# A change to a kernel

A Trainium2 kernel in Tile. Each change is traced through the code before it is run; then its result is given, and at the end why.

## The inputs

From the reference program:

~~~python
D_MODEL = 1024
BATCH = 1
SEQ = 256
DEPTH = 2
CHUNK = 64
MEM_LEN = 256
QBLOCK = 128
EPS = 1e-6
DIFF_HEADS = 4
DIFF_DK = 64
DIFF_DV = 2 * DIFF_DK
DIFF_SCALE = DIFF_DK ** -0.5
MLA_HEADS = 4
MLA_NOPE = 128
MLA_ROPE = 64
MLA_DV = 128
MLA_Q_LORA = 256
MLA_KV_LORA = 128
MLA_SCALE = (MLA_NOPE + MLA_ROPE) ** -0.5
ROPE_BASE = 10000.0
EVEN_SPLITS = (DIFF_HEADS * 2 * DIFF_DK, DIFF_HEADS * 2 * DIFF_DK, DIFF_HEADS * DIFF_DV, MLA_Q_LORA, MLA_KV_LORA, MLA_ROPE)
EVEN_IN = sum(EVEN_SPLITS)
EVEN_MIX = DIFF_HEADS * DIFF_DV + MLA_HEADS * MLA_DV
SB_HEADS = 16
SB_DH = 64
SB_WIDTH = SB_HEADS * SB_DH
SB_SCALE = SB_DH ** -0.5
XA_HEADS = 4
XA_DH = D_MODEL // XA_HEADS
D_FF = 4 * D_MODEL
N_EVEN = (DEPTH + 1) // 2
N_ODD = DEPTH // 2
kernel_name = 'chunk_causal_hybrid_diff_mla_stickbreak'
_drawn_inputs = setup_inputs
def setup_inputs(seed: int = 0) -> dict:
    key = jax.random.key(seed)
    ks = iter(jax.random.split(key, 40))
    def nrm(shape, scale):
        return jax.random.normal(next(ks), shape, jnp.float32) * scale
    def gain(shape):
        return 1.0 + nrm(shape, 0.02)
    L, E, O, D = DEPTH, N_EVEN, N_ODD, D_MODEL
    return {
        'x': nrm((BATCH, SEQ, D), 1.0),
        'mem': nrm((BATCH, MEM_LEN, D), 1.0),
        'ev_norm': gain((E, D)),
        'ev_w_in': nrm((E, D, EVEN_IN), D ** -0.5),
        'diff_lq1': nrm((E, DIFF_DK), 0.1),
        'diff_lk1': nrm((E, DIFF_DK), 0.1),
        'diff_lq2': nrm((E, DIFF_DK), 0.1),
        'diff_lk2': nrm((E, DIFF_DK), 0.1),
        'diff_subln': gain((E, DIFF_DV)),
        'mla_g_cq': gain((E, MLA_Q_LORA)),
        'mla_w_uq': nrm((E, MLA_Q_LORA, MLA_HEADS * (MLA_NOPE + MLA_ROPE)), MLA_Q_LORA ** -0.5),
        'mla_g_ckv': gain((E, MLA_KV_LORA)),
        'mla_w_ukv': nrm((E, MLA_KV_LORA, MLA_HEADS * (MLA_NOPE + MLA_DV)), MLA_KV_LORA ** -0.5),
        'ev_w_out': nrm((E, EVEN_MIX, D), EVEN_MIX ** -0.5),
        'od_norm': gain((O, D)),
        'sb_w_in': nrm((O, D, 3 * SB_WIDTH), D ** -0.5),
        'sb_w_out': nrm((O, SB_WIDTH, D), SB_WIDTH ** -0.5),
        'xa_norm': gain((L, D)),
        'xa_mem_norm': gain((L, D)),
        'xa_wq': nrm((L, D, D), D ** -0.5),
        'xa_wkv': nrm((L, D, 2 * D), D ** -0.5),
        'xa_wo': nrm((L, D, D), D ** -0.5),
        'mlp_norm': gain((L, D)),
        'mlp_w1': nrm((L, D, D_FF), D ** -0.5),
        'mlp_w2': nrm((L, D_FF, D), D_FF ** -0.5),
        'final_norm': gain((D,)),
    }
def setup_inputs(seed=0):
    import zlib
    import numpy as np
    out = dict(_drawn_inputs(seed))
    spreads = {}
    factors = {'ev_norm': 2.723,
     'diff_lk1': 3.028,
     'diff_lq2': 3.193,
     'diff_subln': 4.658,
     'mla_g_cq': 8.0,
     'mla_g_ckv': 8.0,
     'od_norm': 6.231,
     'xa_norm': 8.0,
     'xa_mem_norm': 8.0,
     'final_norm': 2.793}
    for name, (base, spread) in spreads.items():
        noise = np.random.default_rng([zlib.crc32(name.encode()), seed]).standard_normal(out[name].shape)
        drawn = base * np.exp(spread * noise) if base else spread * noise
        out[name] = __import__('jax').numpy.asarray(drawn.astype(out[name].dtype))
    for name, factor in factors.items():
        out[name] = (out[name] * factor).astype(out[name].dtype)
    return out
~~~

## The kernel

This version passes the check below.

~~~python
from contextlib import ExitStack
import numpy as np
import concourse.bass as bass
import concourse.tile as tile
from concourse import mybir
from concourse._compat import with_exitstack
F32 = mybir.dt.float32
F32R = mybir.dt.float32r
AF = mybir.ActivationFunctionType
ALU = mybir.AluOpType
AX = mybir.AxisListType
P = 128
T = 256
D = 1024
KT = D // P
EPS = 1e-6
NEG = -1.0e30
LAMBDA_INIT = 0.8 - 0.6
MLA_SCALE = 192.0 ** -0.5
C_ID, C_PERM, C_ONE = 0, 128, 256
C_COS, C_SIN = 384, 640
C_ALIBI = 896
C_MLA = 1920
C_SB = 2176
C_SCAN = 2304
C_END = 2688
G_EV, G_XA, G_MLP, G_OD, G_FIN, G_MEM = 0, (8, 32), (16, 40), 24, 48, (56, 64)
G_SUB, G_CQ, G_CKV = 72, 73, 75
G_END = 76
class Split:
    def __init__(self, kb):
        self.hi = kb.act.tile([P, KT, T], F32R, name="act_hi", tag="act")
        self.lo = kb.act.tile([P, KT, T], F32R, name="act_lo", tag="act")
class Norm(Split):
    def __init__(self, kb, gain, sums=True):
        super().__init__(kb)
        self.kb, self.gain, self.sums, self.acc = kb, gain, sums, None
    def part(self, src, kt):
        nc = self.kb.nc
        g = self.kb.gains[:, self.gain + kt:self.gain + kt + 1]
        nc.scalar.activation(out=self.hi[:, kt, :], in_=src, func=AF.Copy, scale=g)
        nc.vector.scalar_tensor_tensor(out=self.lo[:, kt, :], in0=src, scalar=g,
                                       in1=self.hi[:, kt, :].bitcast(F32),
                                       op0=ALU.mult, op1=ALU.subtract)
        if self.sums:
            self.square(src)
    def square(self, src):
        kb = self.kb
        nc = kb.nc
        sq = kb.t1("sq")
        nc.scalar.activation(out=sq, in_=src, func=AF.Square)
        if self.acc is None:
            self.acc = sq
        else:
            nc.gpsimd.tensor_tensor(out=self.acc, in0=self.acc, in1=sq, op=ALU.add)
    def finish(self, nat=True, out=None):
        return self.kb.rsqrt_mean([self.acc], D, nat=nat, out=out)
class Final:
    def __init__(self, kb):
        self.kb = kb
        self.y = kb.act.tile([P, KT, T], F32, name="y", tag="act")
        self.sqs = []
    def part(self, src, kt):
        kb = self.kb
        nc = kb.nc
        sq = kb.t1("sqf")
        nc.scalar.activation(out=sq, in_=src, func=AF.Square)
        nc.scalar.activation(out=self.y[:, kt, :], in_=src, func=AF.Copy,
                             scale=kb.gains[:, G_FIN + kt:G_FIN + kt + 1])
        if kt == 0:
            self.acc = sq
        elif kt < KT - 2:
            nc.vector.tensor_tensor(out=self.acc, in0=self.acc, in1=sq, op=ALU.add)
        else:
            if kt == KT - 2:
                self.ps = kb.ps("sm")
                nc.tensor.matmul(self.ps[:, 0:T], lhsT=kb.ones, rhs=self.acc, start=True, stop=False)
            nc.tensor.matmul(self.ps[:, 0:T], lhsT=kb.ones, rhs=sq, start=False, stop=kt == KT - 1)
class Builder:
    def __init__(self, ctx, tc, aps, out):
        self.tc, self.nc, self.aps, self.out = tc, tc.nc, aps, out
        pool = lambda name, bufs, **kw: ctx.enter_context(tc.tile_pool(name=name, bufs=bufs, **kw))
        self.const = pool("const", 1)
        self.raw = pool("raw", 4)
        self.whp = pool("whp", 4)
        self.wlp = pool("wlp", 4)
        self.act = pool("act", 10)
        self.k1 = pool("k1", 10)
        self.k2 = pool("k2", 10)
        self.k4 = pool("k4", 5)
        self.rt = pool("rt", 3)
        self.tiny = pool("tiny", 16)
        self.psum = pool("psum", 1, space=bass.MemoryType.PSUM)
        self.banks = dict(mm=3, sc=2, tr=1, po=1, sm=1)
    def t1(self, name):
        return self.k1.tile([P, T], F32, name=name, tag="k1")
    def t2(self, name, dt=F32):
        return self.k2.tile([P, 2, T], dt, name=name, tag="k2")
    def tn(self, name):
        return self.tiny.tile([P, 8], F32, name=name, tag="tiny")
    def ps(self, tag):
        return self.psum.tile([P, 512], F32, name="ps_" + tag, tag=tag, bufs=self.banks[tag])
    def ps2(self, tag):
        return self.ps(tag).rearrange("p (a b) -> p a b", a=2)
    def unit(self, name, i, width=1024):
        return self.unit_split(self.unit_load(name, i, width), 2)
    def unit_load(self, name, i, width=1024, parts=1):
        raw = self.raw.tile([P, 1024], F32, name="raw", tag="raw")[:, :width]
        w = width // parts
        for c in range(0, width, w):
            self.nc.sync.dma_start(out=raw[:, c:c + w], in_=self.aps[name][i][:, c:c + w])
        return raw
    def unit_split(self, raw, parts=1):
        nc = self.nc
        width = raw.shape[-1]
        wh = self.whp.tile([P, 1024], F32R, name="wh", tag="wh")[:, :width]
        wl = self.wlp.tile([P, 1024], F32R, name="wl", tag="wl")[:, :width]
        w = width // parts
        for c in range(0, width, w):
            s = slice(c, c + w)
            nc.scalar.copy(out=wh[:, s], in_=raw[:, s])
            nc.vector.tensor_tensor(out=wl[:, s], in0=raw[:, s], in1=wh[:, s].bitcast(F32),
                                    op=ALU.subtract)
        return wh, wl
    def passes(self, out, pairs, start=True, stop=True, **kw):
        n = len(pairs)
        for i, ((lh, ll), (rh, rl)) in enumerate(pairs):
            mm = self.nc.tensor.matmul
            mm(out, lhsT=lh, rhs=rh, start=start and i == 0, stop=False, **kw)
            mm(out, lhsT=lh, rhs=rl, start=False, stop=False, **kw)
            mm(out, lhsT=ll, rhs=rh, start=False, stop=stop and i == n - 1, **kw)
    def split_into(self, hi, lo, src):
        self.nc.scalar.copy(out=hi, in_=src)
        self.nc.vector.tensor_tensor(out=lo, in0=src, in1=hi.bitcast(F32), op=ALU.subtract)
    def rsqrt_mean(self, accs, n, w=T, nat=True, out=None):
        ps = self.ps("sm")
        for i, a in enumerate(accs):
            self.nc.tensor.matmul(ps[:, 0:w], lhsT=self.ones, rhs=a, start=i == 0,
                                  stop=i == len(accs) - 1)
        return self.rsqrt_of(ps, n, w, nat, out)
    def rsqrt_of(self, ps, n, w=T, nat=False, out=None):
        nc = self.nc
        if out is not None:
            r = out
        elif w == T:
            r = self.rt.tile([P, 258], F32, name="r", tag="rt")
        else:
            r = self.k2.tile([P, 512], F32, name="r", tag="k2")
        ms = self.k2.tile([P, 512], F32, name="ms", tag="k2")[:, :w]
        y = self.k2.tile([P, 512], F32, name="y", tag="k2")[:, :w]
        nc.scalar.activation(out=y, in_=ps[:, 0:w], func=AF.Ln, scale=1.0 / n, bias=self.eps)
        nc.vector.tensor_scalar(out=ms, in0=ps[:, 0:w], scalar1=1.0 / n, scalar2=EPS,
                                op0=ALU.mult, op1=ALU.add)
        nc.scalar.activation(out=y, in_=y, func=AF.Exp, scale=-0.5)
        nc.vector.tensor_tensor(out=ms, in0=ms, in1=y, op=ALU.mult)
        nc.vector.scalar_tensor_tensor(out=ms, in0=ms, scalar=-0.5, in1=y, op0=ALU.mult, op1=ALU.mult)
        nc.vector.scalar_tensor_tensor(out=r[:, 0:w], in0=ms, scalar=1.5, in1=y, op0=ALU.add,
                                       op1=ALU.mult)
        if nat:
            pt = self.ps("sm")
            for tt in range(2):
                nc.tensor.transpose(out=pt[:, tt * P:(tt + 1) * P], in_=r[:, tt * P:(tt + 1) * P],
                                    identity=self.ident)
            nc.vector.tensor_copy(out=r[:, T:T + 2], in_=pt[:, 0:T:P])
        return r
    def bc2(self, r):
        return r[:, None, 0:T].broadcast_to([P, 2, T])
    def proj_t(self, units, n, ps, i):
        wh, wl = units
        self.passes(ps[:, i, :], [((wh[:, kt * P:(kt + 1) * P], wl[:, kt * P:(kt + 1) * P]),
                                   (n.hi[:, kt, :], n.lo[:, kt, :])) for kt in range(KT)])
    def proj_pair(self, name, i, n):
        ps = self.ps2("mm")
        for k in range(2):
            self.proj_t(self.unit(name, i + k), n, ps, k)
        return ps
    def proj_nat(self, name, i, n):
        ps = self.ps2("mm")
        halves = [self.unit(name, i), self.unit(name, i + 1)]
        for tt in range(2):
            pairs = []
            for kt in range(KT):
                wh, wl = halves[kt // 4]
                s = slice((kt % 4) * T, (kt % 4 + 1) * T)
                ts = slice(tt * P, (tt + 1) * P)
                pairs.append(((n.hi[:, kt, ts], n.lo[:, kt, ts]), (wh[:, s], wl[:, s])))
            self.passes(ps[:, tt, :], pairs)
        return ps
    def evac_nat(self, dst, ps, r):
        for tt in range(2):
            self.nc.scalar.activation(out=dst[:, tt, :], in_=ps[:, tt, :], func=AF.Copy,
                                      scale=r[:, T + tt:T + tt + 1])
    def out_proj(self, name, o, nxt):
        for nt in range(KT):
            u = self.unit(name, nt)
            ps = self.ps2("mm")
            self.proj_t(u, o, ps, 0)
            h = self.hT[:, nt, :]
            self.nc.vector.tensor_tensor(out=h, in0=ps[:, 0, :], in1=h, op=ALU.add)
            nxt.part(h, nt)
    def mem_start(self, l):
        raws = []
        for i in range(2):
            m = self.raw.tile([P, 1024], F32, name="raw", tag="raw")
            self.nc.sync.dma_start(out=m, in_=self.aps["memT"][i])
            raws.append(m)
        n = self.mem_norm[l] = Norm(self, G_MEM[l], sums=l == 0)
        for kt in range(KT):
            n.part(raws[kt // 4][:, (kt % 4) * T:(kt % 4 + 1) * T], kt)
        if l == 0:
            self.rm = self.const.tile([P, 258], F32, name="rm")
            n.finish(out=self.rm)
        self.kT[l] = self.act.tile([P, KT, T], F32, name="kT", tag="act")
        self.vN[l] = self.act.tile([P, 2, D], F32, name="vN", tag="act")
        self.kv_todo[l] = list(range(8))
    def fill(self, l, count):
        nc = self.nc
        for _ in range(count):
            if not self.kv_todo[l]:
                return
            i = self.kv_todo[l].pop(0)
            n = self.mem_norm[l]
            if i < 4:
                ps = self.proj_pair("xkv%d" % l, 2 * i, n)
                nc.vector.tensor_tensor(out=self.kT[l][:, 2 * i:2 * i + 2, :], in0=ps,
                                        in1=self.bc2(self.rm), op=ALU.mult)
            else:
                ps = self.proj_nat("xkv%d" % l, 2 * i, n)
                c = (i - 4) * T
                self.evac_nat(self.vN[l][:, :, c:c + T], ps, self.rm)
    def transposes(self, p2):
        nc = self.nc
        pT = self.k4.tile([P, 2, 384], F32, name="pT", tag="k4")
        for hh in range(2):
            ps = self.ps("tr")
            for b in range(3):
                nc.tensor.transpose(out=ps[:, b * P:(b + 1) * P], in_=p2[:, hh, b * P:(b + 1) * P],
                                    identity=self.ident)
            nc.scalar.copy(out=pT[:, hh, :], in_=ps[:, 0:384])
        return pT
    def pv(self, out, pT, v0, v1):
        nc = self.nc
        nc.tensor.matmul(out, lhsT=v0, rhs=pT[:, 0:T], start=True, stop=False)
        nc.tensor.matmul(out[:, P:T], lhsT=v1, rhs=pT[:, T:384], start=False, stop=True)
    def softmax_rows(self, ps, tabs, scale, normalise):
        nc = self.nc
        lg = self.k4.tile([P, 2, 384], F32, name="lg", tag="k4")
        mx, nm, sums, inv = self.tn("mx"), self.tn("nm"), self.tn("sums"), self.tn("inv")
        seg = ((0, 128), (128, 384))
        for hh in range(2):
            for tt, (a, b) in enumerate(seg):
                nc.vector.tensor_tensor_reduce(out=lg[:, hh, a:b], in0=ps[hh][:, a:b],
                                               in1=tabs[hh][:, 256 - (b - a):256], scale=1.0,
                                               scalar=-3.0e38, op0=ALU.add, op1=ALU.max,
                                               accum_out=mx[:, 2 * hh + tt:2 * hh + tt + 1])
        nc.vector.tensor_scalar(out=nm[:, 0:4], in0=mx[:, 0:4], scalar1=-scale, scalar2=None,
                                op0=ALU.mult)
        for hh in range(2):
            for tt, (a, b) in enumerate(seg):
                c = 2 * hh + tt
                nc.scalar.activation(out=lg[:, hh, a:b], in_=lg[:, hh, a:b], func=AF.Exp,
                                     bias=nm[:, c:c + 1], scale=scale,
                                     accum_out=sums[:, c:c + 1])
        nc.vector.reciprocal(out=inv[:, 0:4], in_=sums[:, 0:4])
        if normalise:
            for hh in range(2):
                for tt, (a, b) in enumerate(seg):
                    c = 2 * hh + tt
                    nc.vector.tensor_scalar(out=lg[:, hh, a:b], in0=lg[:, hh, a:b],
                                            scalar1=inv[:, c:c + 1], scalar2=None, op0=ALU.mult)
        return lg, inv
    def scores(self, parts):
        ps = self.ps("sc")
        n = len(parts)
        for tt, (a, b, s) in enumerate(((0, 128, 128), (128, 384, 256))):
            for i, (q, k) in enumerate(parts):
                self.nc.tensor.matmul(ps[:, a:b], lhsT=q[:, tt * P:(tt + 1) * P], rhs=k[:, 0:s],
                                      start=i == 0, stop=i == n - 1)
        return ps
    def rope(self, dst, x, w):
        nc = self.nc
        ps = self.ps2("sm")
        nc.tensor.matmul(ps[:, 0:w, :], lhsT=self.perm, rhs=x[:, 0:w, :], start=True, stop=True)
        z = self.t2("rope_z")
        cos = self.cos[:, None, :].broadcast_to([P, w, T])
        sin = self.sin[:, None, :].broadcast_to([P, w, T])
        nc.vector.tensor_tensor(out=z[:, 0:w, :], in0=ps[:, 0:w, :], in1=sin, op=ALU.mult)
        nc.vector.tensor_tensor(out=x[:, 0:w, :], in0=x[:, 0:w, :], in1=cos, op=ALU.mult)
        for rows in dst:
            rs = slice(*rows[0])
            nc.vector.tensor_tensor(out=rows[1], in0=x[rs, 0:w, :], in1=z[rs, 0:w, :], op=ALU.add)
    def mixer0(self, n, nxt, first):
        nc = self.nc
        r = n.finish()
        ps_cq = self.ps2("mm")
        for i in range(2):
            self.proj_t(first[i], n, ps_cq, i)
        ps_kv = self.proj_pair("w_in0", 2, n)
        cq = self.t2("cq")
        nc.vector.tensor_tensor(out=cq, in0=ps_cq, in1=self.bc2(r), op=ALU.mult)
        ckr = self.t2("ckr")
        nc.vector.tensor_tensor(out=ckr, in0=ps_kv, in1=self.bc2(r), op=ALU.mult)
        def latent(x, w, gain):
            hi, lo = self.t2("lat_hi", F32R), self.t2("lat_lo", F32R)
            sq = self.t2("lat_sq")
            nc.scalar.activation(out=sq[:, 0:w, :], in_=x[:, 0:w, :], func=AF.Square)
            for i in range(w):
                g = self.gains[:, gain + i:gain + i + 1]
                nc.scalar.activation(out=hi[:, i, :], in_=x[:, i, :], func=AF.Copy, scale=g)
                nc.vector.scalar_tensor_tensor(out=lo[:, i, :], in0=x[:, i, :], scalar=g,
                                               in1=hi[:, i, :].bitcast(F32),
                                               op0=ALU.mult, op1=ALU.subtract)
            return hi, lo, self.rsqrt_mean([sq[:, i, :] for i in range(w)], P * w, nat=w == 1)
        ch, cl, r_ckv = latent(ckr, 1, G_CKV)
        qh, ql, r_cq = latent(cq, 2, G_CQ)
        def diff_proj(pr):
            ps = self.proj_nat("w_in0", 4 + 6 * pr, n)
            av = self.t2("av")
            self.evac_nat(av, ps, r)
            ps = self.proj_pair("w_in0", 6 + 6 * pr, n)
            q = self.t2("dq")
            nc.vector.scalar_tensor_tensor(out=q, in0=ps, scalar=0.125, in1=self.bc2(r),
                                           op0=ALU.mult, op1=ALU.mult)
            ps = self.proj_pair("w_in0", 8 + 6 * pr, n)
            k = self.t2("dk")
            nc.vector.tensor_tensor(out=k, in0=ps, in1=self.bc2(r), op=ALU.mult)
            return q, k, av
        d0 = diff_proj(0)
        self.late_constants()
        uh, ul = self.unit("w_ukv", 0)
        qk = self.act.tile([P, KT, T], F32, name="mla_qk", tag="act")
        qn, kn = qk[:, 0:4, :], qk[:, 4:8, :]
        qv = self.act.tile([P, KT, T], F32, name="mla_qv", tag="act")
        qr, vb = qv[:, 0:4, :], qv[:, 4:8, :].rearrange("p (a b) c -> p a (b c)", a=2)
        for pr in range(2):
            ps = self.ps2("mm")
            for i in range(2):
                s = slice((2 * pr + i) * P, (2 * pr + i + 1) * P)
                self.passes(ps[:, i, :], [((uh[:, s], ul[:, s]), (ch[:, 0, :], cl[:, 0, :]))])
            nc.vector.tensor_tensor(out=kn[:, 2 * pr:2 * pr + 2, :], in0=ps, in1=self.bc2(r_ckv),
                                    op=ALU.mult)
        for tt in range(2):
            ps = self.ps("mm")
            ts = slice(tt * P, (tt + 1) * P)
            self.passes(ps, [((ch[:, 0, ts], cl[:, 0, ts]), (uh[:, 512:1024], ul[:, 512:1024]))])
            nc.scalar.activation(out=vb[:, tt, :], in_=ps, func=AF.Copy,
                                 scale=r_ckv[:, T + tt:T + tt + 1])
        uh, ul = self.unit("w_uqn", 0)
        for pr in range(2):
            ps = self.ps2("mm")
            for i in range(2):
                pairs = []
                for k in range(2):
                    s = slice(k * 512 + (2 * pr + i) * P, k * 512 + (2 * pr + i + 1) * P)
                    pairs.append(((uh[:, s], ul[:, s]), (qh[:, k, :], ql[:, k, :])))
                self.passes(ps[:, i, :], pairs)
            nc.vector.tensor_tensor(out=qn[:, 2 * pr:2 * pr + 2, :], in0=ps, in1=self.bc2(r_cq),
                                    op=ALU.mult)
        uh, ul = self.unit("w_uqr", 0, 512)
        ps = self.ps2("mm")
        for i in range(2):
            pairs = []
            for k in range(2):
                s = slice(k * 256 + i * P, k * 256 + (i + 1) * P)
                pairs.append(((uh[:, s], ul[:, s]), (qh[:, k, :], ql[:, k, :])))
            self.passes(ps[:, i, :], pairs)
        qx = self.t2("qx")
        nc.vector.tensor_tensor(out=qx, in0=ps, in1=self.bc2(r_cq), op=ALU.mult)
        nc.gpsimd.memset(qr, 0.0)
        self.rope([((0, 64), qr[0:64, 0::2, :]), ((64, 128), qr[64:128, 1::2, :])], qx, 2)
        kr = self.t1("kr")
        self.rope([((0, 128), kr[:, None, :])], ckr[:, 1:2, :], 1)
        d1 = diff_proj(1)
        self.mem_start(0)
        o_all = Split(self)
        oh, ol = o_all.hi, o_all.lo
        def mla_pair(pr):
            ps = [self.scores([(qn[:, h, :], kn[:, h, :]), (qr[:, h, :], kr)])
                  for h in (2 * pr, 2 * pr + 1)]
            p2, _ = self.softmax_rows(ps, (self.mla_mask, self.mla_mask), MLA_SCALE, True)
            pT = self.transposes(p2)
            po = self.ps2("po")
            for hh in range(2):
                c = slice((2 * pr + hh) * P, (2 * pr + hh + 1) * P)
                self.pv(po[:, hh, :], pT[:, hh, :], vb[:, 0, c], vb[:, 1, c])
            k = 4 + 2 * pr
            self.split_into(oh[:, k:k + 2, :], ol[:, k:k + 2, :], po)
        def diff_pair(pr, q, k, av):
            pd = self.k4.tile([P, 2, 384], F32, name="pd", tag="k4")
            for hd in range(2):
                h = 2 * pr + hd
                ps = [self.scores([(q[rs, hd, :], k[rs, hd, :])])
                      for rs in (slice(0, 64), slice(64, 128))]
                tab = self.alibi[:, h * T:(h + 1) * T]
                e, inv = self.softmax_rows(ps, (tab, tab), 1.0, False)
                c2 = self.tn("c2")
                nc.vector.tensor_scalar(out=c2[:, 0:2], in0=inv[:, 2:4], scalar1=self.neglam,
                                        scalar2=None, op0=ALU.mult)
                for tt, (a, b) in enumerate(((0, 128), (128, 384))):
                    nc.vector.tensor_scalar(out=e[:, 1, a:b], in0=e[:, 1, a:b],
                                            scalar1=c2[:, tt:tt + 1], scalar2=None, op0=ALU.mult)
                    nc.vector.scalar_tensor_tensor(out=pd[:, hd, a:b], in0=e[:, 0, a:b],
                                                   scalar=inv[:, tt:tt + 1], in1=e[:, 1, a:b],
                                                   op0=ALU.mult, op1=ALU.add)
            pT = self.transposes(pd)
            po = self.ps2("po")
            for hd in range(2):
                c = slice(hd * P, (hd + 1) * P)
                self.pv(po[:, hd, :], pT[:, hd, :], av[:, 0, c], av[:, 1, c])
            o = self.t2("do")
            nc.scalar.copy(out=o, in_=po)
            sq = self.t2("dsq")
            nc.scalar.activation(out=sq, in_=po, func=AF.Square)
            rs = self.rsqrt_mean([sq.rearrange("p a b -> p (a b)")], P, w=512, nat=False)
            nc.vector.scalar_tensor_tensor(out=o, in0=o, scalar=self.gsub,
                                           in1=rs.rearrange("p (a b) -> p a b", a=2),
                                           op0=ALU.mult, op1=ALU.mult)
            self.split_into(oh[:, 2 * pr:2 * pr + 2, :], ol[:, 2 * pr:2 * pr + 2, :], o)
        diff_pair(0, *d0)
        mla_pair(0)
        diff_pair(1, *d1)
        mla_pair(1)
        self.fill(0, 8)
        self.out_proj("w_out0", o_all, nxt)
    def mixer1(self, n, nxt):
        nc = self.nc
        o = Split(self)
        r = None
        for g in range(4):
            if r is None:
                r = n.finish()
            ps = self.proj_pair("w_in1", 6 * g, n)
            q = self.t2("sq_q")
            nc.vector.tensor_tensor(out=q, in0=ps, in1=self.bc2(r), op=ALU.mult)
            ps = self.proj_pair("w_in1", 6 * g + 2, n)
            k = self.t2("sq_k")
            nc.vector.tensor_tensor(out=k, in0=ps, in1=self.bc2(r), op=ALU.mult)
            ps = self.proj_nat("w_in1", 6 * g + 4, n)
            v = self.t2("sq_v")
            self.evac_nat(v, ps, r)
            for pp in range(2):
                ps = [self.ps("sc") for _ in range(2)]
                for tt, (a, b, s) in enumerate(((0, 128, 128), (128, 384, 256))):
                    for hh in range(2):
                        rs = slice(64 * hh, 64 * hh + 64)
                        nc.tensor.matmul(ps[hh][:, a:b], lhsT=q[rs, pp, tt * P:(tt + 1) * P],
                                         rhs=k[rs, pp, 0:s], start=True, stop=True)
                beta = self.k4.tile([P, 2, 384], F32, name="beta", tag="k4")
                keep = self.k4.tile([P, 2, 384], F32, name="keep", tag="k4")
                sfx = self.k4.tile([P, 2, 384], F32, name="sfx", tag="k4")
                for hh in range(2):
                    z, bt, kp, c = ps[hh][:, 0:384], beta[:, hh, :], keep[:, hh, :], sfx[:, hh, :]
                    diag = z.rearrange("p (b c) -> p b c", b=3)[:, 0::2, :]
                    nc.vector.tensor_tensor(out=diag, in0=diag, op=ALU.add,
                                            in1=self.sb_mask[:, None, :].broadcast_to([P, 2, P]))
                    nc.scalar.activation(out=kp, in_=z, func=AF.Sigmoid, scale=-0.125)
                    nc.scalar.activation(out=bt, in_=z, func=AF.Sigmoid, scale=0.125)
                    nc.vector.tensor_tensor_scan(out=c[:, ::-1], data0=kp[:, ::-1], data1=self.scan1,
                                                 initial=1.0, op0=ALU.mult, op1=ALU.add)
                    for a, b in ((0, 127), (128, 383)):
                        nc.vector.tensor_tensor(out=bt[:, a:b], in0=bt[:, a:b], in1=c[:, a + 1:b + 1],
                                                op=ALU.mult)
                        nc.gpsimd.memset(bt[:, b:b + 1], 0.0)
                pT = self.transposes(beta)
                po = self.ps("po")[:, 0:T]
                for blk, (a, b, t0) in enumerate(((0, 256, 0), (256, 384, 128))):
                    for hh in range(2):
                        rs = slice(64 * hh, 64 * hh + 64)
                        cs = slice((2 * pp + hh) * 64, (2 * pp + hh) * 64 + 64)
                        nc.tensor.matmul(po[rs, t0:T], lhsT=v[:, blk, cs], rhs=pT[:, hh, a:b],
                                         start=blk == 0, stop=blk == 1)
                kt = 2 * g + pp
                self.split_into(o.hi[:, kt, :], o.lo[:, kt, :], po)
        self.tc.keep_in_program_order(
            nc.scalar.preload_act_table_set("natural_log_exp_and_others"))
        self.fill(1, 2)
        self.out_proj("w_out1", o, nxt)
    def cross(self, l, n, nxt):
        nc = self.nc
        o = Split(self)
        kT, vN = self.kT[l], self.vN[l]
        sc = self.tn("sc")
        r = n.finish()
        nc.vector.tensor_scalar(out=sc[:, 0:2], in0=r[:, T:T + 2], scalar1=1.0 / 16.0, scalar2=None,
                                op0=ALU.mult)
        for pr in range(2):
            ps = []
            for hh in range(2):
                h = 2 * pr + hh
                pq = self.proj_pair("wq%d" % l, 2 * h, n)
                q = self.t2("xq")
                nc.scalar.copy(out=q, in_=pq)
                z = self.ps2("sc")
                for tt in range(2):
                    for i in range(2):
                        nc.tensor.matmul(z[:, tt, :], lhsT=q[:, i, tt * P:(tt + 1) * P],
                                         rhs=kT[:, 2 * h + i, :], start=i == 0, stop=i == 1)
                ps.append(z)
            self.fill(1, 2 if l == 0 else 1)
            pT = self.k4.tile([P, 2, 2, T], F32, name="xpT", tag="k4")
            for hh in range(2):
                z = ps[hh]
                nm, sums, inv = self.tn("nm"), self.tn("sums"), self.tn("inv")
                nc.vector.tensor_reduce(out=nm[:, 0:2], in_=z, axis=AX.X, op=ALU.max, negate=True)
                nc.vector.tensor_tensor(out=nm[:, 0:2], in0=nm[:, 0:2], in1=sc[:, 0:2], op=ALU.mult)
                e = self.t2("xe")
                for tt in range(2):
                    nc.scalar.activation(out=e[:, tt, :], in_=z[:, tt, :], func=AF.Exp,
                                         bias=nm[:, tt:tt + 1], scale=sc[:, tt:tt + 1],
                                         accum_out=sums[:, tt:tt + 1])
                nc.vector.reciprocal(out=inv[:, 0:2], in_=sums[:, 0:2])
                for tt in range(2):
                    nc.vector.tensor_scalar(out=e[:, tt, :], in0=e[:, tt, :],
                                            scalar1=inv[:, tt:tt + 1], scalar2=None, op0=ALU.mult)
                pst = self.ps2("tr")
                for mb in range(2):
                    for tt in range(2):
                        nc.tensor.transpose(out=pst[:, mb, tt * P:(tt + 1) * P],
                                            in_=e[:, tt, mb * P:(mb + 1) * P], identity=self.ident)
                nc.scalar.copy(out=pT[:, hh], in_=pst)
            for hh in range(2):
                h = 2 * pr + hh
                po = self.ps2("po")
                for i in range(2):
                    c = slice(h * T + i * P, h * T + (i + 1) * P)
                    for mb in range(2):
                        nc.tensor.matmul(po[:, i, :], lhsT=vN[:, mb, c], rhs=pT[:, hh, mb, :],
                                         start=mb == 0, stop=mb == 1)
                self.split_into(o.hi[:, 2 * h:2 * h + 2, :], o.lo[:, 2 * h:2 * h + 2, :], po)
        self.out_proj("wo%d" % l, o, nxt)
    def mlp(self, l, n, nxt):
        nc = self.nc
        accs = None
        fs = []
        TAIL = 2
        def w2_part(j, u, nts):
            wh, wl = u
            fh, fl = fs[j // 2]
            i = j % 2
            for nt in nts:
                s = slice(nt * P, (nt + 1) * P)
                out = accs[nt // 2][:, nt % 2, :]
                self.passes(out, [((wh[:, s], wl[:, s]), (fh[:, i, :], fl[:, i, :]))],
                            start=j == 0 and nt % 2 == 0, stop=j == 31, skip_group_check=True)
        r = None
        tail = []
        for j in range(17):
            if j < 16:
                if r is None:
                    r = n.finish(nat=False)
                ps = self.proj_pair("w1_%d" % l, 2 * j, n)
                m = self.t2("m")
                nc.vector.scalar_tensor_tensor(out=m, in0=ps, scalar=0.0, in1=self.bc2(r),
                                               op0=ALU.max, op1=ALU.mult)
                fh, fl = self.t2("fh", F32R), self.t2("fl", F32R)
                nc.scalar.activation(out=fh, in_=m, func=AF.Square)
                nc.vector.tensor_tensor(out=m, in0=m, in1=m, op=ALU.mult)
                nc.vector.tensor_tensor(out=fl, in0=m, in1=fh.bitcast(F32), op=ALU.subtract)
                fs.append((fh, fl))
            if j == 0:
                continue
            if accs is None:
                accs = [self.ps2(tag) for tag in ("sc", "sc", "tr", "po")]
            for k in (2 * j - 2, 2 * j - 1):
                u = self.unit("w2_%d" % l, k)
                if k < 32 - TAIL:
                    w2_part(k, u, range(8))
                else:
                    tail.append((k, u))
        for pr in range(4):
            for k, u in tail:
                w2_part(k, u, (2 * pr, 2 * pr + 1))
            for i in range(2):
                h = self.hT[:, 2 * pr + i, :]
                nc.vector.tensor_tensor(out=h, in0=accs[pr][:, i, :], in1=h,
                                        op=ALU.add)
                nxt.part(h, 2 * pr + i)
    def late_constants(self):
        nc = self.nc
        self.load_c(C_COS, C_END)
        lqk = self.const.tile([P, 4, 64], F32, name="lqk")
        nc.sync.dma_start(out=lqk, in_=self.aps["lam"])
        lam = self.const.tile([P, 4], F32, name="lam")
        prod = self.t1("prod")[:, 0:P].rearrange("p (a b) -> p a b", a=2)
        nc.vector.tensor_tensor(out=prod, in0=lqk[:, 0::2, :], in1=lqk[:, 1::2, :], op=ALU.mult)
        nc.vector.tensor_reduce(out=lam[:, 0:2], in_=prod, axis=AX.X, op=ALU.add)
        nc.scalar.activation(out=lam[:, 0:2], in_=lam[:, 0:2], func=AF.Exp)
        nc.vector.tensor_tensor(out=lam[:, 2:3], in0=lam[:, 0:1], in1=lam[:, 1:2], op=ALU.subtract)
        nc.vector.tensor_scalar(out=lam[:, 2:3], in0=lam[:, 2:3], scalar1=LAMBDA_INIT, scalar2=-1.0,
                                op0=ALU.add, op1=ALU.mult)
        self.neglam = lam[:, 2:3]
        gsub = self.const.tile([P, 1], F32, name="gsub")
        nc.vector.tensor_scalar(out=gsub, in0=self.gains[:, G_SUB:G_SUB + 1],
                                scalar1=1.0 - LAMBDA_INIT, scalar2=None, op0=ALU.mult)
        self.gsub = gsub
    def build(self):
        nc = self.nc
        self.kT, self.vN, self.kv_todo, self.mem_norm = {}, {}, {}, {}
        self.hT = self.const.tile([P, KT, T], F32, name="hT")
        self.gains = self.const.tile([P, G_END], F32, name="gains")
        nc.scalar.preload_act_table_set("natural_log_exp_and_others")
        self.eps = self.const.tile([P, 1], F32, name="eps")
        nc.vector.memset(self.eps, EPS)
        nc.sync.dma_start(out=self.gains, in_=self.aps["gains"])
        load_x = lambda i: nc.sync.dma_start(out=self.hT[:, 2 * i:2 * i + 2, :], in_=self.aps["xT"][i])
        cst = self.const.tile([P, C_END], F32, name="cst")
        load_c = lambda a, b: nc.sync.dma_start(out=cst[:, a:b], in_=self.aps["cst"][:, a:b])
        col = lambda a, w: cst[:, a:a + w]
        self.ident, self.perm, self.ones = col(C_ID, P), col(C_PERM, P), col(C_ONE, P)
        self.cos, self.sin = col(C_COS, T), col(C_SIN, T)
        self.alibi, self.mla_mask = col(C_ALIBI, 4 * T), col(C_MLA, T)
        self.sb_mask, self.scan1 = col(C_SB, P), col(C_SCAN, 384)
        load_x(0)
        w0 = self.unit_load("w_in0", 0, 1024, 2)
        load_x(1)
        load_x(2)
        load_x(3)
        w1 = self.unit_load("w_in0", 1)
        self.load_c = load_c
        load_c(0, C_COS)
        n = Norm(self, G_EV, sums=False)
        first = []
        for kt in range(KT):
            h = self.hT[:, kt, :]
            n.part(h, kt)
            sq = self.t1("sq")
            nc.gpsimd.tensor_tensor(out=sq, in0=h, in1=h, op=ALU.mult)
            if kt == 0:
                n.acc = sq
            else:
                nc.gpsimd.tensor_tensor(out=n.acc, in0=n.acc, in1=sq, op=ALU.add)
            if kt == 1:
                first.append(self.unit_split(w0, 2))
        first.append(self.unit_split(w1))
        xa = Norm(self, G_XA[0])
        self.mixer0(n, xa, first)
        self.mem_start(1)
        ml = Norm(self, G_MLP[0])
        self.cross(0, xa, ml)
        od = Norm(self, G_OD)
        self.mlp(0, ml, od)
        xa = Norm(self, G_XA[1])
        self.mixer1(od, xa)
        ml = Norm(self, G_MLP[1])
        self.cross(1, xa, ml)
        fin = Final(self)
        self.mlp(1, ml, fin)
        r = self.rsqrt_of(fin.ps, D)
        ov = self.out.rearrange("(k p) t -> p k t", p=P)
        rb = r[:, None, 0:T].broadcast_to([P, 2, T])
        for i, (eng, dma) in enumerate(((nc.vector, nc.sync), (nc.vector, nc.scalar),
                                        (nc.vector, nc.sync), (nc.gpsimd, nc.scalar))):
            y = fin.y[:, 2 * i:2 * i + 2, :]
            eng.tensor_tensor(out=y, in0=y, in1=rb, op=ALU.mult)
            dma.dma_start(out=ov[:, 2 * i:2 * i + 2, :], in_=y)
@with_exitstack
def trunk_kernel(ctx: ExitStack, tc: tile.TileContext, aps, out):
    Builder(ctx, tc, aps, out).build()
def _kt_by_cols(w, cols):
    k, n = w.shape
    a = w.reshape(k // P, P, n // cols, cols).transpose(2, 1, 0, 3)
    return np.ascontiguousarray(a).reshape(n // cols, P, (k // P) * cols)
def _t_units(w):
    return _kt_by_cols(w, P)
def _nat_units(w):
    n = w.shape[1]
    a = w.reshape(2, 4, P, n // T, T).transpose(3, 0, 2, 1, 4)
    return np.ascontiguousarray(a).reshape(n // T * 2, P, 1024)
def _row_units(w):
    return np.ascontiguousarray(w).reshape(w.shape[0] // P, P, w.shape[1])
def _constants():
    c = np.zeros((P, C_END), np.float32)
    i = np.arange(P)
    c[i, C_ID + i] = 1.0
    swap = (i // 64) * 64 + (i % 64 + 32) % 64
    c[swap, C_PERM + i] = 1.0
    c[:, C_ONE:C_ONE + P] = 1.0
    inv = np.float32(10000.0) ** (-np.arange(32, dtype=np.float32) / np.float32(32))
    ang = np.arange(T, dtype=np.float32)[None, :] * inv[:, None]
    cos, sin = np.cos(ang), np.sin(ang)
    c[:, C_COS:C_COS + T] = np.concatenate([cos, cos, cos, cos], 0)
    c[:, C_SIN:C_SIN + T] = np.concatenate([-sin, sin, -sin, sin], 0)
    t = np.arange(P, 2 * P)[:, None]
    s = np.arange(T)[None, :]
    hidden = (s // 64) > (t // 64)
    for h in range(4):
        slope = np.float32(2.0 ** (-2.0 * (h + 1)))
        c[:, C_ALIBI + h * T:C_ALIBI + (h + 1) * T] = np.where(
            hidden, np.float32(NEG), -slope * np.abs(t - s).astype(np.float32))
    c[:, C_MLA:C_MLA + T] = np.where(hidden, np.float32(NEG), np.float32(0))
    d = np.arange(P)
    sb = np.where(d[None, :] >= d[:, None], np.float32(NEG), np.float32(0))
    sb[:, P - 1] = -NEG
    c[:, C_SB:C_SB + P] = sb
    last = np.zeros(384, np.float32)
    last[[127, 383]] = 1.0
    c[:, C_SCAN:C_SCAN + 384] = last[::-1]
    return c
def _layout(x, mem, ev_norm, ev_w_in, diff_lq1, diff_lk1, diff_lq2, diff_lk2, diff_subln, mla_g_cq,
            mla_w_uq, mla_g_ckv, mla_w_ukv, ev_w_out, od_norm, sb_w_in, sb_w_out, xa_norm,
            xa_mem_norm, xa_wq, xa_wkv, xa_wo, mlp_norm, mlp_w1, mlp_w2, final_norm):
    a = {}
    a["xT"] = np.ascontiguousarray(
        x[0].T.reshape(4, 2, P, T).transpose(0, 2, 1, 3)).reshape(4, P, 2, T)
    a["memT"] = np.ascontiguousarray(
        mem[0].T.reshape(2, 4, P, T).transpose(0, 2, 1, 3)).reshape(2, P, 1024)
    cols = [ev_norm[0], xa_norm[0], mlp_norm[0], od_norm[0], xa_norm[1], mlp_norm[1], final_norm,
            xa_mem_norm[0], xa_mem_norm[1], diff_subln[0], mla_g_cq[0], mla_g_ckv[0]]
    a["gains"] = np.ascontiguousarray(np.concatenate([c.reshape(-1, P) for c in cols], 0).T)
    a["cst"] = _constants()
    a["lam"] = np.ascontiguousarray(np.broadcast_to(
        np.stack([diff_lq1[0], diff_lk1[0], diff_lq2[0], diff_lk2[0]])[None], (P, 4, 64)))
    w = ev_w_in[0]
    aq, ak, av = w[:, 0:512], w[:, 512:1024], w[:, 1024:1536]
    cq, ckv, kr = w[:, 1536:1792], w[:, 1792:1920], w[:, 1920:1984]
    parts = [_t_units(cq), _t_units(ckv), _t_units(np.concatenate([kr, kr], 1))]
    for pr in range(2):
        s = slice(pr * T, (pr + 1) * T)
        parts += [_nat_units(av[:, s]), _t_units(aq[:, s]), _t_units(ak[:, s])]
    a["w_in0"] = np.concatenate(parts, 0)
    uq = mla_w_uq[0].reshape(256, 4, 192)
    a["w_uqn"] = _kt_by_cols(uq[:, :, :128].reshape(256, 512), 512)
    a["w_uqr"] = _kt_by_cols(uq[:, :, 128:].reshape(256, 256), 256)
    ukv = mla_w_ukv[0].reshape(P, 4, 256)
    a["w_ukv"] = np.concatenate([ukv[:, :, :128].reshape(P, 512),
                                 ukv[:, :, 128:].reshape(P, 512)], 1)[None]
    a["w_out0"] = _t_units(ev_w_out[0])
    w = sb_w_in[0]
    parts = []
    for g in range(4):
        s = slice(g * T, (g + 1) * T)
        parts += [_t_units(w[:, 0:1024][:, s]), _t_units(w[:, 1024:2048][:, s]),
                  _nat_units(w[:, 2048:3072][:, s])]
    a["w_in1"] = np.concatenate(parts, 0)
    a["w_out1"] = _t_units(sb_w_out[0])
    for l in range(2):
        a["wq%d" % l] = _t_units(xa_wq[l])
        a["xkv%d" % l] = np.concatenate([_t_units(xa_wkv[l][:, :D]), _nat_units(xa_wkv[l][:, D:])], 0)
        a["wo%d" % l] = _t_units(xa_wo[l])
        a["w1_%d" % l] = _t_units(mlp_w1[l])
        a["w2_%d" % l] = _row_units(mlp_w2[l])
    return {k: np.ascontiguousarray(v) for k, v in a.items()}
def kernel(**inputs):
    import concourse.bacc as bacc
    from concourse.bass_utils import run_bass_kernel_spmd
    host = _layout(**{k: np.asarray(v) for k, v in inputs.items()})
    nc = bacc.Bacc("TRN2", target_bir_lowering=False, num_devices=1)
    arrays, aps = {}, {}
    for name, a in host.items():
        arrays["in_" + name] = a
        aps[name] = nc.dram_tensor("in_" + name, a.shape, mybir.dt.from_np(a.dtype),
                                   kind="ExternalInput").ap()
    out = nc.dram_tensor("out_T", (D, T), F32, kind="ExternalOutput").ap()
    with tile.TileContext(nc, schedule_with_timeline_sim=True) as tc:
        trunk_kernel(tc, aps, out)
    r = run_bass_kernel_spmd(nc, [arrays], core_ids=[0])
    return np.ascontiguousarray(r.results[0]["out_T"].T)[None]
~~~

## The check

Each version is built for the chip and then run in the instruction-level simulator with its race detector on. The run must end, and the outputs must be finite and agree with the reference within bounds. A version can fail by a data race, a semaphore race, a deadlock, NaN or inf, wrong values, a read of memory that it has not written, or a refusal by the build. The simulator fills memory that was never written with NaN and refuses most reads of bytes that still belong to an earlier tile. Tile gives a tile its slot at its first write; tiles of one tag take their slots in the order in which the code first writes them, while other ready work may be reordered; a deadlock over slots is found when the kernel is built.

## Change 1, to the kernel above

~~~diff
--- before.py
+++ after.py
@@ -65,8 +65,9 @@
         nc = kb.nc
         sq = kb.t1("sqf")
         nc.scalar.activation(out=sq, in_=src, func=AF.Square)
-        nc.scalar.activation(out=self.y[:, kt, :], in_=src, func=AF.Copy,
-                             scale=kb.gains[:, G_FIN + kt:G_FIN + kt + 1])
+        nc.gpsimd.tensor_scalar(out=self.y[:, kt, :], in0=src,
+                                scalar1=kb.gains[:, G_FIN + kt:G_FIN + kt + 1], scalar2=0.0,
+                                op0=ALU.mult, op1=ALU.add)
         if kt == 0:
             self.acc = sq
         elif kt < KT - 2:
@@ -85,9 +86,9 @@
         self.whp = pool("whp", 4)
         self.wlp = pool("wlp", 4)
         self.act = pool("act", 10)
-        self.k1 = pool("k1", 10)
+        self.k1 = pool("k1", 6)
         self.k2 = pool("k2", 10)
-        self.k4 = pool("k4", 5)
+        self.k4 = pool("k4", 6)
         self.rt = pool("rt", 3)
         self.tiny = pool("tiny", 16)
         self.psum = pool("psum", 1, space=bass.MemoryType.PSUM)
@@ -132,6 +133,10 @@
     def split_into(self, hi, lo, src):
         self.nc.scalar.copy(out=hi, in_=src)
         self.nc.vector.tensor_tensor(out=lo, in0=src, in1=hi.bitcast(F32), op=ALU.subtract)
+    def split2(self, name, src):
+        hl = self.k4.tile([P, 4, T], F32R, name=name, tag="k4")
+        self.split_into(hl[:, 0:2, :], hl[:, 2:4, :], src)
+        return hl[:, 0:2, :], hl[:, 2:4, :]
     def rsqrt_mean(self, accs, n, w=T, nat=True, out=None):
         ps = self.ps("sm")
         for i, a in enumerate(accs):
@@ -484,20 +489,21 @@
         nc.vector.tensor_scalar(out=sc[:, 0:2], in0=r[:, T:T + 2], scalar1=1.0 / 16.0, scalar2=None,
                                 op0=ALU.mult)
         for pr in range(2):
-            ps = []
+            ps, vs = [], []
             for hh in range(2):
                 h = 2 * pr + hh
+                kh, kl = self.split2("xk", kT[:, 2 * h:2 * h + 2, :])
+                vs.append(self.split2("xv", vN[:, :, h * T:(h + 1) * T]))
                 pq = self.proj_pair("wq%d" % l, 2 * h, n)
-                q = self.t2("xq")
-                nc.scalar.copy(out=q, in_=pq)
+                qh, ql = self.t2("xqh", F32R), self.t2("xql", F32R)
+                self.split_into(qh, ql, pq)
                 z = self.ps2("sc")
                 for tt in range(2):
-                    for i in range(2):
-                        nc.tensor.matmul(z[:, tt, :], lhsT=q[:, i, tt * P:(tt + 1) * P],
-                                         rhs=kT[:, 2 * h + i, :], start=i == 0, stop=i == 1)
+                    ts = slice(tt * P, (tt + 1) * P)
+                    self.passes(z[:, tt, :], [((qh[:, i, ts], ql[:, i, ts]), (kh[:, i, :], kl[:, i, :]))
+                                              for i in range(2)])
                 ps.append(z)
             self.fill(1, 2 if l == 0 else 1)
-            pT = self.k4.tile([P, 2, 2, T], F32, name="xpT", tag="k4")
             for hh in range(2):
                 z = ps[hh]
                 nm, sums, inv = self.tn("nm"), self.tn("sums"), self.tn("inv")
@@ -517,15 +523,14 @@
                     for tt in range(2):
                         nc.tensor.transpose(out=pst[:, mb, tt * P:(tt + 1) * P],
                                             in_=e[:, tt, mb * P:(mb + 1) * P], identity=self.ident)
-                nc.scalar.copy(out=pT[:, hh], in_=pst)
-            for hh in range(2):
                 h = 2 * pr + hh
+                vh, vl = vs[hh]
+                ph, pl = self.split2("xp", pst)
                 po = self.ps2("po")
                 for i in range(2):
-                    c = slice(h * T + i * P, h * T + (i + 1) * P)
-                    for mb in range(2):
-                        nc.tensor.matmul(po[:, i, :], lhsT=vN[:, mb, c], rhs=pT[:, hh, mb, :],
-                                         start=mb == 0, stop=mb == 1)
+                    c = slice(i * P, (i + 1) * P)
+                    self.passes(po[:, i, :], [((vh[:, mb, c], vl[:, mb, c]), (ph[:, mb, :], pl[:, mb, :]))
+                                              for mb in range(2)])
                 self.split_into(o.hi[:, 2 * h:2 * h + 2, :], o.lo[:, 2 * h:2 * h + 2, :], po)
         self.out_proj("wo%d" % l, o, nxt)
     def mlp(self, l, n, nxt):
~~~

### Trace

1. Hunks in order.
 - `Final.part`: the scaled copy into `y` moves from ScalarE to GpSimd `tensor_scalar`, in `act` and `gains`.
 - Pools: `k1` 10→6 slots, `k4` 5→6 slots.
 - New `split2`: a `[P, 4, T]` F32R tile of tag `k4`, with halves hi `0:2` and lo `2:4`.
 - `cross`, scores: splits of `kT` ("xk") and `vN` ("xv") are made in the first `hh` loop, before `self.fill`. `q` becomes `xqh`/`xql` in `k2`, and scores go through `passes` into the `sc` banks.
 - `cross`, values: the `xpT` tile goes. Each `hh` splits `pst` (bank `tr`) into "xp", then accumulates into `po` by `passes` with `vs[hh]`.

2. `Final.part`. `src` is `self.hT[:, 2 * pr + i, :]`, `y` is an `act` tile and `gains` is a `[P, 76]` SBUF tile. Every operand is in SBUF, so the Trainium skill's PSUM page, which bars GpSimd from PSUM, is respected. `scalar1` is a `[P, 1]` column G_FIN+kt (48..55) and `scalar2` is an immediate 0.0, so the value is src·g+0. The writer of `gains` is the first DMA in `build`. The later `eng.tensor_tensor` on `y` is a tracked dependency. Nothing is wrong here.

3. Space. A `k1` slot is 256·4 = 1024 B, so four fewer is −4096 B. A `k4` slot was already 4096 B, because `xpT` was `[P, 2, 2, T]`. One more slot is +4096 B, and the size stays at 4·256·4 = 4096 B. The net change is 0 B.

4. Do six `k1` slots deadlock? At the start, `n.acc` holds one slot and each following `sq` dies at its GpSimd add. `prod` is short. `kr` lives through `mla_pair(1)`, and beside it stand the accumulator of `mem_start(0)` and one `sq`. In `out_proj`, `nxt.acc` holds one and the squares pass through. In `Final`, `acc` is read by the matmul at kt=6, and the last two `sqf` go straight to a matmul. At most about three must be live at once, so each awaited release depends only on earlier code.

5. Do six `k4` slots suffice in `cross`? First writes per `pr` run xk0, xv0, xk1, xv1, xp0, xp1, which is six. `xk` frees after its own scores, `xv` and `xp` after their `hh` value matmuls. For `pr`=1, xk0 can take the freed xk0 slot and xv0 the freed xk1 slot. xk1 may need xv0 or xp0 of `pr`=0, whose last reader is a `pr`=0 matmul earlier in the code. No wait points forward. `k2` has ten slots and needs xqh, xql, e and the `fill` traffic, which holds no `k2` tile; that also closes.

6. Matmul groups. For `z[:, tt, :]`, `passes` gives six matmuls: the first has `start`, the last `stop`. tt=0 finishes before tt=1 starts in the same bank, so the bit clearing that the Trainium skill's PSUM page describes touches only a finished group, whose data stays. The same holds for `po[:, i, :]`. Shapes: lhsT `[128, 128]`, rhs `[128, 256]`; all are F32R on both sides. In `split_into` with `pst`, VectorE has one PSUM input and one SBUF input, which is legal.
 `po` and `tr` have one bank each. hh=0's `po` is read by `split_into` before hh=1's `po` is first written, and `pst` of hh=0 likewise, so these serialize without a cycle.

7. Moved reads: who writes `kT` and `vN` before the splits? For l=0, `self.fill(0, 8)` in `mixer0` runs before `out_proj`, so items 0..7 are done. The `xk`/`xv` splits in `cross(0)` see complete tiles.

8. For l=1 the work is spread out. `mem_start(1)` sets `self.kv_todo[1] = list(range(8))` before `cross(0)`. Running the calls by hand:
 - `cross(0)`, pr=0: `fill(1, 2)` does items 0, 1; pr=1 does items 2, 3. All of `kT[1]` is written.
 - `mixer1`: `self.fill(1, 2)` does items 4, 5. With `c = (i - 4) * T` these write `vN[1]` columns 0:256 and 256:512.
 - `cross(1)`, pr=0: `fill(1, 1)` does item 6, columns 512:768.
 - `cross(1)`, pr=1: `fill(1, 1)` does item 7, columns 768:1024.
 The `kT` reads are therefore all covered by items 0..3.

9. Is each `xv` source written before its split in `cross(1)`? The line is `vs.append(self.split2("xv", vN[:, :, h * T:(h + 1) * T]))`, and it stands above `self.fill(1, 2 if l == 0 else 1)`.
 - pr=0, h=0: columns 0:256, item 4, done in `mixer1`.
 - pr=0, h=1: columns 256:512, item 5, done.
 - pr=1, h=2: columns 512:768, item 6, done by the fill of pr=0.
 - pr=1, h=3: columns 768:1024, item 7, which is traced only in the `fill` after this `hh` loop. At the split nothing has written these bytes of `vN[1]`.
 In the old code the value matmul came after `fill` within the same `pr`, so head 3 was written in time. The moved read now precedes its only writer.

10. Can dependency tracking rescue this? It follows the traced order: the split's `scalar.copy` reads first, and the later `evac_nat` write becomes a write-after-read that waits for it. No reordering can place the write in front. The fault is certain on every schedule.

11. What do the bytes hold? `act` has ten slots. First writes up to the end of `fill(0, 8)` are: first Norm 2, `mla_qk`, `mla_qv`, memory Norm 2, `o_all` 2, `kT[0]`, `vN[0]`, ten in all. `vN[1]` is first written much later, in `mixer1`, with many `act` tiles in between, so its slot is a recycled one. Columns 768:1024 of both rows then still belong to an earlier tile. A never-written slot would hold NaN, but the refusal of the stale read comes at the copy itself.

12. Weighing. The pool resizing, the GpSimd operand placement, the PSUM groups and the slot order close. One fault stands: in `cross(1)`, pr=1, hh=1, the "xv" split reads head 3 of `vN[1]` ahead of item 7 of `fill`. It is met on every schedule and at the read, before any wrong value could reach an output. The forecast is a failure as a read of bytes that the tile has not written and that still hold another tile's data.

Verdict before the run: it reads memory that it has not written, or goes out of bounds (chance of passing: 3 in 100).

### Result

The version read memory that it had not written, or went out of bounds.

~~~text
RuntimeError: Attempt to read data for sbuf tensor vN_2060 (id: 266) accessed memory that's potentially conflicting with
  - act_hi_2063 (line 32, id: 269)
~~~

## Trying a fix

Step 9 found it. `vN_2060` (id 266) is `vN[1]`; `act_hi_2063` (id 269), three tiles on past `ml`'s pair, is `o.hi` of `cross(0)`, the slot's earlier holder. Only head 3 is unwritten; splitting `vN` after `self.fill` covers every head and leaves the fill schedule alone.

~~~diff
--- before.py
+++ after.py
@@ -490,9 +490,8 @@
                                 op0=ALU.mult)
         for pr in range(2):
-            ps, vs = [], []
+            ps = []
             for hh in range(2):
                 h = 2 * pr + hh
                 kh, kl = self.split2("xk", kT[:, 2 * h:2 * h + 2, :])
-                vs.append(self.split2("xv", vN[:, :, h * T:(h + 1) * T]))
                 pq = self.proj_pair("wq%d" % l, 2 * h, n)
                 qh, ql = self.t2("xqh", F32R), self.t2("xql", F32R)
@@ -525,5 +524,5 @@
                                             in_=e[:, tt, mb * P:(mb + 1) * P], identity=self.ident)
                 h = 2 * pr + hh
-                vh, vl = vs[hh]
+                vh, vl = self.split2("xv", vN[:, :, h * T:(h + 1) * T])
                 ph, pl = self.split2("xp", pst)
                 po = self.ps2("po")
~~~

Item 7 is now traced before the head 3 split, so that read waits for its writer. The `k4` order becomes xk0, xk1, xv0, xp0, xv1, xp1: still six tiles per `pr`, with shorter lives for xv and no wait on later code. Space is unchanged. The first run likely stopped before `mlp(1)` and `Final`, so the GpSimd scaling there remains the residual risk; it closes on reading. Chance of passing: 93 in 100.

The patched version passed the check.

The run confirms that the "xv" split below `self.fill` reads written bytes, in the simulator only; it was not run on a chip. The patch cures the fault: head 3's split now waits for its writer. It gives up the early place of the `vN` splits, which no longer stand before `fill` in either layer. A loop of its own directly below `self.fill` would also do, by reading.

## Why change 1 failed

A tracked dependency follows the traced order, so a read placed above its only writer never waits for it; that most reads must not touch an earlier tile's bytes is the check's own rule. Before the change, the value matmul stood below `fill` in the same `pr`, and that protected it. A chip would be harmed (not run): head 3 of the second layer would use stale data.

The trace in hindsight. The forecast was right, by the true cause. Step 9 decided it: head 3 needs item 7, which "is traced only in the `fill` after this `hh` loop". Step 8's recount of the fill items holds.

Step 11's recycled slot agrees with the message. The patched version's pass also supports, in the simulator only, steps 2 to 4 and 6 on the GpSimd operands, the space, the six `k1` slots and the PSUM groups. In the first version, step 5's order of `k4` tiles ran only as far as the refused read. A deadlock over slots is found when the kernel is built, though, and the first version failed in its run, so neither that order nor the six `k1` slots deadlocked even before the patch; the pass shows that the new order does not deadlock either. No second fault was named.

To carry over. When a read is moved above a call that writes its tile piece by piece, list which piece each call has written, trip by trip and layer by layer, and match every piece to its reader.
